# A change to a kernel

A Trainium2 kernel in raw Bass. Each change is traced through the code before it is run; then its result is given, and at the end why.

## The inputs

From the reference program:

~~~python
D_MODEL = 1024
BATCH = 1
SEQ = 1024
DEPTH = 2
DEC_BATCH = 8
DEC_SEQ = 1
PAST_LEN = 4096
PAGE_SIZE = 128
HEAD_DIM = 64
N_RET_HEADS = 4
N_MLSTM_HEADS = 4
N_GDN_HEADS = 4
N_NSA_HEADS = 4
D_RET = N_RET_HEADS * HEAD_DIM
D_MLSTM = N_MLSTM_HEADS * HEAD_DIM
D_GDN = N_GDN_HEADS * HEAD_DIM
D_NSA = N_NSA_HEADS * HEAD_DIM
D_MIX = D_RET + D_MLSTM + D_GDN + D_NSA
CHUNK = 64
GDN_CONV = 4
NSA_KV_ROWS = 6
NSA_CACHE_ROWS = 4
CMP_STRIDE = 16
CMP_LEN = 2 * CMP_STRIDE
SLC_BLOCK = 64
SLC_TOPK = 16
WINDOW = 512
Q_BLOCK = 128
T5_BUCKETS = 32
T5_MAX_DIST = 1024
ROPE_BASE = 10000.0
D_FF = 2816
FFN_CONV = 3
EPS = 1e-6
IN_WIDTHS = (D_RET, D_RET, D_RET, D_RET,
             D_MLSTM, D_MLSTM, D_MLSTM, N_MLSTM_HEADS, N_MLSTM_HEADS, D_MLSTM,
             3 * D_GDN, N_GDN_HEADS, N_GDN_HEADS, D_GDN,
             D_NSA, NSA_KV_ROWS * HEAD_DIM, 3 * N_NSA_HEADS)
D_IN = sum(IN_WIDTHS)
IN_SPLITS = tuple(int(s) for s in np.cumsum(IN_WIDTHS)[:-1])
~~~

The reference program's inputs, by name, type and shape:

~~~text
x_prompt: float32 [1, 1024, 1024]
x_sample: float32 [8, 1, 1024]
cache_nsa_kv: float32 [2, 320, 128, 4, 64]
cache_swa_kv: float32 [2, 8, 512, 2, 64]
state_ret: float32 [2, 8, 4, 64, 64]
state_mlstm_C: float32 [2, 8, 4, 64, 64]
state_mlstm_n: float32 [2, 8, 4, 64]
state_mlstm_m: float32 [2, 8, 4]
state_gdn: float32 [2, 8, 4, 64, 64]
state_gdn_conv: float32 [2, 8, 3, 768]
state_ffn_conv: float32 [2, 8, 2, 2816]
page_table: int32 [8, 32]
rel_bias: float32 [32, 4]
norm_pre_mix: float32 [2, 1024]
w_in: float32 [2, 1024, 3740]
mlstm_b_i: float32 [2, 4]
mlstm_b_f: float32 [2, 4]
gdn_conv_w: float32 [2, 4, 768]
gdn_A_log: float32 [2, 4]
gdn_dt_bias: float32 [2, 4]
nsa_cmp_pe: float32 [2, 32, 2, 64]
nsa_cmp_w: float32 [2, 2, 32, 64, 64]
ret_norm: float32 [2, 256]
mlstm_norm: float32 [2, 256]
gdn_norm: float32 [2, 256]
w_out: float32 [2, 1024, 1024]
norm_post_mix: float32 [2, 1024]
norm_pre_ffn: float32 [2, 1024]
w_ffn_gate: float32 [2, 1024, 2816]
w_ffn_up: float32 [2, 1024, 2816]
ffn_conv_w: float32 [2, 3, 2816]
w_ffn_down: float32 [2, 2816, 1024]
norm_post_ffn: float32 [2, 1024]
~~~

## The kernel

This version passes the check below. Parts that the changes do not touch are left out, as marked.

~~~python
import math
from contextlib import ExitStack
import numpy as np
import concourse.bass as bass
from concourse import mybir
F32 = mybir.dt.float32
F32R = mybir.dt.float32r
I32 = mybir.dt.int32
ALU = mybir.AluOpType
ACT = mybir.ActivationFunctionType
AX = mybir.AxisListType
ds = bass.ds
P = 128
D = 1024
KD = D // P
SEQ = 1024
NB = 8
DEPTH = 2
NT = SEQ // P
# ... lines 20 to 22 left out
XROWS = ROWS + 3 * P
PADROWS = 8
# ... lines 25 to 31 left out
HD = 64
H = 4
# ... lines 34 to 42 left out
NQ, NKV, NG = 3088, 3344, 3728
# ... lines 44 to 76 left out
def program(nc, io):
    with ExitStack() as ctx:
        kit = Kit(nc, ctx)
        S = kit.sem
        def sb(c, name, shape, dt=F32):
            return c.enter_context(nc.sbuf_tensor(name, shape, dt))
        ps = ctx.enter_context(nc.psum_tensor("ps", [P, 8, 512], F32))
        ident = sb(ctx, "ident", [P, P])
        mhalf = sb(ctx, "mhalf", [P, 16])
        zrow = sb(ctx, "zrow", [P, 1024])
        x_cur = nc.dram_tensor("x_cur", (XROWS, D), F32, kind="Internal").ap()
        z = nc.dram_tensor("z", (PADROWS + ROWS, DIN), F32, kind="Internal").ap()
        y_mix = nc.dram_tensor("y_mix", (XROWS, D), F32, kind="Internal").ap()
# ... lines 90 to 93 left out
        page_in = [ctx.enter_context(nc.semaphore(f"page_in{k}")) for k in range(NHALF)]
# ... lines 95 to 98 left out
            def _(dve):
                link = Link(dve, S("v"))
                link(nc.vector.memset(zrow[:], 0.0))
                link(nc.vector.memset(mhalf[:], -0.5), S("zeroed"))
# ... lines 103 to 140 left out
            def _(sp):
                st = Loads(sp, S("st"))
                st(io["y_prompt"][0], x_cur[0:SEQ, :])
                st(io["y_sample"][:, 0, :], x_cur[SEQ:TOK, :])
                st.all_in()
# ... lines 146 to 148 left out
    nc, S, ps, z, ident, mhalf, x_cur = kit.nc, kit.sem, env["ps"], env["z"], env["ident"], env["mhalf"], env["x_cur"]
    V, A, G_ = nc.vector, nc.scalar, nc.gpsimd
# ... lines 151 to 158 left out
        def sb(name, shape, dt=F32):
            return c.enter_context(nc.sbuf_tensor(name, shape, dt))
# ... lines 161 to 235 left out
                def turn(t):
                    pe.wait_ge(S("x_normed"), t + 1)
                    if t:
                        pe.wait_ge(S("h_ready"), t)
                    for k in range(KD):
                        m = nc.tensor.transpose(ps[:, 6 + k // 4, (k % 4) * P:(k % 4) * P + P], xn[:, t % 2, k * P:k * P + P], ident[:])
                    m.then_inc(S("turned"), 1)
# ... lines 243 to 394 left out
def project_out(kit, env, io, l, h_hi, h_lo):
    nc, S, ps, ident, mhalf = kit.nc, kit.sem, env["ps"], env["ident"], env["mhalf"]
    x_cur, y_mix = env["x_cur"], env["y_mix"]
    V, A = nc.vector, nc.scalar
    with ExitStack() as c:
        def sb(name, shape, dt=F32):
            return c.enter_context(nc.sbuf_tensor(name, shape, dt))
# ... lines 402 to 421 left out
        with nc.Block(no_gpsimd_drain=True) as b:
# ... lines 423 to 498 left out
            def _(act):
# ... lines 500 to 513 left out
                def x_square(t):
                    act.wait_ge(S("x2_ready"), t + 1)
                    A.activation(xn[:, t % 2], xt[:, t % 3], ACT.Square, scale=1.0 / 32.0,
                                 accum_out=stat(3, t)).then_inc(S("x_squared"), 1)
# ... lines 518 to 534 left out
            def _(pool):
                for t in range(TT):
                    for j, (added, done) in enumerate((("y_eps", "y_rms"), ("x_eps", "x_rms"))):
                        pool.wait_ge(S(added), t + 1)
                        nc.gpsimd.tensor_tensor(stat(3 * j + 2, t), stat(3 * j + 1, t), mhalf[:, 0:1], ALU.pow).then_inc(S(done), 1)
# ... lines 540 to 595 left out
    nc, S, ps, ident, f_all = kit.nc, kit.sem, env["ps"], env["ident"], env["f_all"]
    with ExitStack() as c:
        def sb(name, shape, dt=F32):
            return c.enter_context(nc.sbuf_tensor(name, shape, dt))
# ... lines 600 to 728 left out
def ffn_down(kit, env, io, l):
    nc, S, ps, mhalf, x_cur, f_all = kit.nc, kit.sem, env["ps"], env["mhalf"], env["x_cur"], env["f_all"]
    V, A = nc.vector, nc.scalar
# ... lines 732 to 736 left out
    with ExitStack() as c:
        def sb(name, shape, dt=F32):
            return c.enter_context(nc.sbuf_tensor(name, shape, dt))
# ... lines 740 to 760 left out
        def sums(t):
            q = 2 * (t % G)
            return ps[0:height(t), q:q + 2, :].rearrange("p a n -> p (a n)")
        with nc.Block(no_gpsimd_drain=True) as b:
# ... lines 765 to 790 left out
            def _(pe):
                for s in range(STEPS):
# ... lines 793 to 795 left out
                    for i in range(G):
# ... lines 797 to 801 left out
                        for half in range(2):
                            out, part = ps[0:n, 2 * i + half, :], slice(half * 512, half * 512 + 512)
# ... lines 804 to 810 left out
            def _(act):
# ... lines 812 to 819 left out
                def square(t):
# ... lines 821 to 824 left out
                    A.activation(junk[0:n], y[0:n, t % G], ACT.Square, scale=1.0 / 32.0,
                                 accum_out=ss[0:n, 0, t:t + 1]).then_inc(S("y_squared"), 1)
# ... lines 827 to 834 left out
            def _(pool):
                for t in range(TT):
                    n = height(t)
                    pool.wait_ge(S("y_eps"), t + 1)
                    nc.gpsimd.tensor_tensor(ss[0:n, 2, t:t + 1], ss[0:n, 1, t:t + 1], mhalf[0:n, 0:1], ALU.pow).then_inc(S("y_rms"), 1)
            @b.vector
            def _(dve):
# ... lines 842 to 851 left out
                def take(t):
                    wait_sums(dve, t)
                    if t >= G:
                        dve.wait_ge(S("x2_ready"), t - G + 1)
                    V.tensor_copy(y[0:height(t), t % G], sums(t)).then_inc(S("y_taken"), 1)
# ... lines 857 to 882 left out
        def sb(name, shape):
            return ctx.enter_context(nc.sbuf_tensor(name, shape, F32))
# ... lines 885 to 905 left out
class PromptTiles:
    def __init__(self, nc, ctx, states):
        def sb(name, *shape):
            return ctx.enter_context(nc.sbuf_tensor("r_" + name, [P, *shape], F32))
        self.Sret, self.Caug, self.Sgdn, self.mprev = states.Sret, states.Caug, states.Sgdn, states.mprev
        self.zq, self.vr, self.vm, self.gz = sb("zq", 2, 4, 256), sb("vr", 2, 256), sb("vm", 2, H, HD + 1), sb("gz", 2, 3, 256)
# ... lines 912 to 935 left out
    def col(self, i, t):
# ... lines 937 to 942 left out
    S, z = kit.sem, env["z"]
# ... lines 944 to 1004 left out
    nc, S, mhalf = kit.nc, kit.sem, env["mhalf"]
    G_ = nc.gpsimd
    link = Link(pool, S("p"))
# ... lines 1008 to 1015 left out
def prompt_tensor(kit, env, R, pe):
    nc, S, ps, ident = kit.nc, kit.sem, env["ps"], env["ident"]
    T = nc.tensor
    def turn(kind, t, parts):
        number = turn_number(kind, t)
        if number > 1:
            pe.wait_ge(S("turn_read"), number - 1)
        for i, src in enumerate(parts):
            m = T.transpose(ps[:, 2, i * P:i * P + P], src, ident[:])
        m.then_inc(S("turned"), 1)
# ... lines 1026 to 1183 left out
def prompt_scalar(kit, env, R, act):
    nc, S, ps = kit.nc, kit.sem, env["ps"]
    A = nc.scalar
    link = Link(act, S("a"))
# ... lines 1188 to 1193 left out
    def head_sums(j, t, done):
        if t:
            act.wait_ge(S(done), t)
        for h in range(H):
            m = A.activation(R.sqj[:, j * H + h, :], R.o3[:, t % 2, j, h, :], ACT.Square, scale=0.125,
                             accum_out=R.ss12[:, t % 2, j * H + h:j * H + h + 1])
# ... lines 1200 to 1284 left out
def prompt_vector(kit, env, R, dve):
    nc, S, ps, ident = kit.nc, kit.sem, env["ps"], env["ident"]
    V = nc.vector
    link = Link(dve, S("v"))
# ... lines 1289 to 1304 left out
    def bias(j):
# ... lines 1306 to 1325 left out
    link(V.tensor_tensor(qa[:, CROW], qa[:, IC], qa[:, BC], ALU.subtract), S("cols"))
# ... lines 1327 to 1359 left out
    for t in range(-1, NT + 1):
# ... lines 1361 to 1378 left out
        if prep:
            dve.wait_ge(S(f"heads_in{qo}"), 48 * (n // 2 + 1))
            zr = R.zq[:, qo, 0:2].rearrange("p a (h d) -> p (a h) d", d=HD).rearrange("p h (w d) -> p (h w) d", w=2)
# ... lines 1382 to 1447 left out
        if prep:
            dve.wait_ge(S("scores"), n + 1)
# ... lines 1450 to 1491 left out
            def _(sp):
                prompt_sync(kit, env, io, l, R, sp, beside)
            @b.gpsimd
            def _(pool):
                prompt_pool(kit, env, R, pool)
            @b.tensor
            def _(pe):
                prompt_tensor(kit, env, R, pe)
            @b.scalar
            def _(act):
                prompt_scalar(kit, env, R, act)
            @b.vector
            def _(dve):
                prompt_vector(kit, env, R, dve)
# ... lines 1506 to 1519 left out
def sample_heads(ld, io, z, dst, a, groups, pitch=256):
    s0 = PADROWS + SEQ
    for h in range(H):
        src = z[s0:s0 + NB, a + h * HD:a + h * HD + pitch * (groups - 1) + HD] if groups == 1 else \
# ... lines 1524 to 1528 left out
        def sb(name, shape):
            return ctx.enter_context(nc.sbuf_tensor(name, shape, F32))
# ... lines 1531 to 1586 left out
def recurrent_sample(kit, env, io, l, data, pd):
    nc, S, ps, ident, mhalf, kept = kit.nc, kit.sem, env["ps"], env["ident"], env["mhalf"], env["kept"]
    V, A = nc.vector, nc.scalar
# ... lines 1590 to 1596 left out
    with ExitStack() as c:
        def sb(name, shape):
            return c.enter_context(nc.sbuf_tensor(name, shape, F32))
# ... lines 1600 to 1607 left out
        scale = sb("d_scale", [P, 3])
        part = sb("d_part", [P, 4, HD])
# ... lines 1610 to 1616 left out
        col = sb("d_col", [R, 25])
# ... lines 1618 to 1620 left out
        with nc.Block() as b:
            @b.sync
            def _(sp):
                for x in prompt_loads(kit, env, io, l, pd, sp):
                    x.all_in()
            @b.tensor
            def _(pe):
# ... lines 1628 to 1632 left out
                def collect(i, bank):
                    nc.tensor.matmul(ps[0:R, bank, 0:HD], repT[:], part[:, i], start=True, stop=True).then_inc(S("collected"), 1)
# ... lines 1635 to 1643 left out
                def outputs():
                    pe.wait_ge(S("g_out"), 1)
                    collect(2, 3)
                    pe.wait_ge(S("r_read"), 1)
                    pe.wait_ge(S("m_out"), 1)
                    collect(3, 7)
# ... lines 1650 to 1653 left out
            def _(pool):
                nc.gpsimd.memset(pd.wb[:], 0.0).then_inc(S("wb_zero"), 1)
                pool.wait_ge(S("g_squares"), 1)
                nc.gpsimd.tensor_tensor(cc(RR, 2), cc(SS, 2), mhalf[0:R, 0:2], ALU.pow).then_inc(S("g_r"), 1)
                pool.wait_ge(S("squares"), 1)
                nc.gpsimd.tensor_tensor(cc(RR3, 3), cc(SS3, 3), mhalf[0:R, 0:3], ALU.pow).then_inc(S("r_ready"), 1)
# ... lines 1660 to 1679 left out
            def _(dve):
# ... lines 1681 to 1765 left out
                link(V.scalar_tensor_tensor(ml[:].rearrange("p d e -> p (d e)"), ml[:].rearrange("p d e -> p (d e)"), scale[:, 1:2],
# ... lines 1767 to 1774 left out
                link(V.reciprocal(cc(DEN), cc(DEN)))
# ... lines 1776 to 1785 left out
                link(V.tensor_tensor(y[:], o3[:], cc(RR3, 3).unsqueeze(2).to_broadcast([R, 3, HD]), ALU.mult))
# ... lines 1787 to 1793 left out
    nc, S, ps = kit.nc, kit.sem, env["ps"]
    V, A = nc.vector, nc.scalar
    with ExitStack() as c:
        def sb(name, shape):
            return c.enter_context(nc.sbuf_tensor(name, shape, F32))
# ... lines 1799 to 1804 left out
            def _(sp):
                ld = Loads(sp, S("ld"))
                ld(rel[0:32, :], io["rel_bias"])
                ld(oneh[:], io["c_onehot"])
                sp.wait_ge(S("rows_ready"), H)
                ld(env["wdist"].rearrange("h p n -> p h n"), rows_sb[:])
                ld.all_in()
            @b.vector
            def _(dve):
                link = Link(dve, S("v"))
                link(V.memset(relb[:], 1.0))
                dve.wait_ge(S("ld"), 32)
                link(V.tensor_copy(relb[0:32], bc(rel[0:32, :], H, [32, H, P])), S("rel_ready"))
                for h in range(H):
                    dve.wait_ge(S("looked_up"), h + 1)
                    link(V.tensor_copy(rows_sb[:, h, :].rearrange("p (a n) -> p a n", a=4), ps[:, 0:4, 0:TWC // 4]), S("rows_ready"))
            @b.tensor
            def _(pe):
                pe.wait_ge(S("rel_ready"), 1)
                for h in range(H):
                    if h:
                        pe.wait_ge(S("rows_ready"), h)
                    for a in range(4):
                        m = nc.tensor.matmul(ps[:, a, 0:TWC // 4], relb[:, h, :], oneh[:, a * (TWC // 4):(a + 1) * (TWC // 4)],
                                             start=True, stop=True)
                    m.then_inc(S("looked_up"), 1)
        kit.clear()
class PromptData:
    def __init__(self, nc, ctx, wb, peadd):
# ... lines 1834 to 1842 stand in the diff
        self.ng = sb("p_ng", [P, NT, H, 3])
        self.T = sb("p_T", [P, H, SEQ])
        self.TW = sb("p_TW", [P, H, WIN + P])
        self.valid = sb("p_valid", [P, NT])
# ... lines 1847 to 1853 stand in the diff
NC = SEQ // 16 - 1
def prompt_loads(kit, env, io, l, pd, sp):
    S, z = kit.sem, env["z"]
    zr = z[PADROWS:PADROWS + SEQ, :]
    ld = Loads(sp, S("p_ld"))
    ld(pd.zk[:], zr[:, NKV:NKV + 384].rearrange("(t p) n -> p t n", p=P))
    pin = Loads(sp, S("pe_in"))
    pin(pd.pe_in[:], io["nsa_cmp_pe"][ds(l, 1)].rearrange("a j c d -> (a j) (c d)"))
    sp.wait_ge(S("wb_zero"), 1)
    lw = Loads(sp, S("wb_in"))
# ... lines 1864 to 1870 stand in the diff
    for h in range(H):
        base = h * P * TWC + P - 1
        ld2(pd.T[:, h, :], bass.AP(wt, base, [[TWC - 1, P], [1, SEQ]]))
        ld2(pd.TW[:, h, :], bass.AP(wt, base + TL, [[TWC - 1, P], [1, WIN + P]]))
    ld2(pd.valid[:], io["c_valid"])
    return (ld, ldq, pin, lw, ld2)
def prompt_turns_pe(kit, env, pd, pe, between):
    nc, S, ps, ident = kit.nc, kit.sem, env["ps"], env["ident"]
    pe.wait_ge(S("p_ld"), 16)
    g = 0
    for kind in range(3 + H):
        for half in range(2):
# ... lines 1883 to 1887 left out
            if g >= 3:
                pe.wait_ge(S("p_read"), g - 2)
            for i in range(4):
                t = 4 * half + i
                if kind == 0:
# ... lines 1893 to 1902 stand in the diff
    pe.wait_ge(S("peT"), 1)
    pe.wait_ge(S("wb_in"), 32)
    for j in range(32):
        m = nc.tensor.matmul(ps[:, 4, 0:NC + 2], pd.wb[:, j, :], pd.cT[:, j:j + 16 * (NC + 1) + 1:16],
                             start=(j == 0), stop=(j == 31))
    m.then_inc(S("compressed"), 1)
    between[-2]()
    pe.wait_ge(S("kc"), 1)
    nc.tensor.transpose(ps[0:64, 5, 0:P], pd.kc[:], ident[:]).then_inc(S("vc_turned"), 1)
def prompt_turns_act(kit, env, pd, act):
    nc, S, ps = kit.nc, kit.sem, env["ps"]
    g = 0
# ... lines 1915 to 1927 stand in the diff
def prompt_turns_dve(kit, env, pd, dve, link):
    nc, S, ps = kit.nc, kit.sem, env["ps"]
    V = nc.vector
    dve.wait_ge(S("ng_exp"), 1)
    link(V.tensor_scalar(pd.ng[:], pd.ng[:], 1.0, None, ALU.add))
    link(V.reciprocal(pd.ng[:], pd.ng[:]))
    dve.wait_ge(S("vc_turned"), 1)
    link(V.tensor_copy(pd.vc[:], ps[0:64, 5, HD:P]))
def prompt_keys_dve(kit, env, pd, dve, link):
    S, ps = kit.sem, env["ps"]
    V = kit.nc.vector
    dve.wait_ge(S("compressed"), 1)
    link(V.memset(pd.kc[:], 0.0))
    link(V.tensor_copy(pd.peadd[:], ps[:, 4, NC + 1:NC + 2]))
    link(V.tensor_scalar(pd.kc[:, 0:NC], ps[:, 4, 0:NC], pd.peadd[:, 0:1], None, ALU.add), S("kc"))
# ... lines 1943 to 1964 stand in the diff
        def sb(name, shape):
# ... lines 1966 to 2124 stand in the diff
                    x.all_in()
        kit.clear()
SL, SCM, SWN, SNW = 0, PAST, PAST + 256, PAST + 256 + WIN
NDEC = SNW + 8
NSLOT = 33
# ... lines 2130 to 2133 left out
        def sb(name, shape, dt=F32):
            return ctx.enter_context(nc.sbuf_tensor(name, shape, dt))
# ... lines 2136 to 2142 left out
def sample_tables(kit, env, io, tabs):
    nc, S, ps, ident = kit.nc, kit.sem, env["ps"], env["ident"]
    V = nc.vector
    with ExitStack() as c:
        def sb(name, shape, dt=F32):
            return c.enter_context(nc.sbuf_tensor(name, shape, dt))
# ... lines 2149 to 2151 left out
        part = sb("t_part", [P, 1], I32)
        low3 = sb("t_low3", [P, 1], I32)
        with nc.Block() as b:
            @b.sync
            def _(sp):
                ld = Loads(sp, S("ld"))
                for g in range(16):
                    ld(ptab[8 * g:8 * g + 8, :], io["page_table"].rearrange("b (t g) -> g (b t)", g=16)[g]
                       .partition_broadcast(8), slow=True)
                ld(rel[0:32, :], io["rel_bias"])
                ld(oneh[:], io["c_onehot_dec"])
                ld.all_in()
            @b.gpsimd
            def _(pool):
                nc.gpsimd.iota(part[:], [[0, 1]], base=0, channel_multiplier=1).then_inc(S("numbered"), 1)
            @b.vector
            def _(dve):
# ... lines 2169 to 2171 left out
                link(V.tensor_copy(tabs.spread[:], ident[0:32, 0:32].unsqueeze(2).to_broadcast([32, 32, 4])), S("rel_ready"))
                dve.wait_ge(S("ld"), 16 * 18)
                dve.wait_ge(S("numbered"), 1)
                link(V.tensor_scalar(low3[:], part[:], 7, None, ALU.bitwise_and))
                link(V.tensor_scalar(ptab[:], ptab[:], 8, None, ALU.mult))
                link(V.tensor_tensor(tabs.rows[:, 0, :], ptab[:], low3[:].to_broadcast([P, 2 * NB]), ALU.add))
# ... lines 2178 to 2184 left out
            def _(pe):
                pe.wait_ge(S("ld"), 16 * 18)
                pe.wait_ge(S("rel_ready"), 1)
                for j in range(32):
                    a = SL + (j // 16) * 2048 + j % 16
                    nc.tensor.matmul(ps[:, 0, j * H:j * H + H], oneh[:, a:a + 16 * 127 + 1:16], rel[:], start=True, stop=True)
                for j in range(4):
                    a = SWN + j
                    nc.tensor.matmul(ps[:, 0, 128 + j * H:128 + j * H + H], oneh[:, a:a + 4 * 127 + 1:4], rel[:], start=True, stop=True)
                nc.tensor.matmul(ps[0:1, 0, 160:160 + H], oneh[:, SNW:SNW + 1], rel[:], start=True, stop=True)
                nc.tensor.matmul(ps[0:H, 1, 0:256], rel[:], oneh[:, SCM:SCM + 256],
                                 start=True, stop=True).then_inc(S("looked_up"), 1)
        kit.clear()
def nsa_sample(kit, env, io, l):
    nc, S, ps, ident, tabs = kit.nc, kit.sem, env["ps"], env["ident"], env["tabs"]
    z, y_mix, page_in = env["z"], env["y_mix"], env["page_in"]
    V, A, G_ = nc.vector, nc.scalar, nc.gpsimd
# ... lines 2202 to 2204 left out
    with ExitStack() as c:
        def sb(name, shape, dt=F32):
            return c.enter_context(nc.sbuf_tensor(name, shape, dt))
# ... lines 2208 to 2210 left out
        kT = sb("e_kT", [P, 4, 4, 2, P])
# ... lines 2212 to 2220 left out
        ng = sb("e_ng", [H, NB, 3])
# ... lines 2222 to 2235 left out
        mx = sb("e_mx", [P, H * NB])
# ... lines 2237 to 2249 left out
        zq = flat_kT[0:NB, 3072:3724]
# ... lines 2251 to 2257 left out
        with nc.Block() as b:
            @b.sync
            def _(sp):
# ... lines 2261 to 2276 left out
                sp.wait_ge(S("y_ready"), 1)
# ... lines 2278 to 2317 left out
            def _(pe):
                def keys(n):
# ... lines 2320 to 2322 left out
                    if n >= 2:
                        pe.wait_ge(S("kT"), 2 * (n - 1))
# ... lines 2325 to 2328 left out
                def scores(n):
                    bb, jg = n // QTR, n % QTR
                    pe.wait_ge(S("kT"), 2 * n + 2)
# ... lines 2332 to 2345 left out
                def cmp_rows(bb):
                    pe.wait_ge(S("s_read"), bb + 1)
                    pe.wait_ge(S("taken"), bb + 1)
# ... lines 2349 to 2379 left out
                def turn_max(bb):
                    pe.wait_ge(S("s_mx"), bb + 1)
                    nc.tensor.transpose(ps[0:H, 6, 0:P], mx[:, 0:H], ident[:]).then_inc(S("mx_turned"), 1)
# ... lines 2383 to 2385 left out
                def values(bb):
                    pe.wait_ge(S("s_exp"), bb + 1)
                    for s in range(32):
                        nc.tensor.matmul(ps[0:H, 6, 0:HD], ss[:, bb, s, :], half_batch(bb, s // 16)[:, s % 16, 192:256], start=(s == 0), stop=False)
                    nc.tensor.matmul(ps[0:H, 6, 0:HD], ss[0:1, bb, 32, :], vnew[:, bb, 0, :], start=False, stop=True).then_inc(S("s_pv"), 1)
                    pe.wait_ge(S("s_sums"), bb + 1)
                    nc.tensor.matmul(ps[0:H, 6, HD:HD + 1], mx[:, 0:H], tabs.ones[:, 0:1], start=True, stop=True).then_inc(S("s_out"), 1)
# ... lines 2393 to 2397 left out
                def window(i):
                    if i == 0:
                        pe.wait_ge(S("w_mx"), 1)
                        nc.tensor.transpose(ps[0:32, 6, 0:P], mx[:], ident[:]).then_inc(S("wmx_turned"), 1)
# ... lines 2402 to 2452 left out
                nc.tensor.matmul(ps[:, 6, 0:32], tabs.ones[0:HD, :], mx[0:HD, :], start=True, stop=True).then_inc(S("qpe_summed"), 1)
# ... lines 2454 to 2498 left out
                m.then_inc(S("c_summed"), 1)
# ... lines 2500 to 2505 left out
            def _(act):
                def keys(n):
                    for T in range(2):
# ... lines 2509 to 2511 left out
                        A.activation(kT[:, n % 4, :, T, :], ps[:, 2 * (n % 2) + T, :].rearrange("p (j n) -> p j n", j=4),
                                     ACT.Copy).then_inc(S("kT"), 1)
                def score_rows(bb):
# ... lines 2515 to 2517 left out
                    A.activation(srow[:], ps[0:MS, 4 + bb % 2, 0:256], ACT.Copy).then_inc(S("s_rows"), 1)
                def cmp_exp(bb):
                    act.wait_ge(S("c_max"), bb + 1)
                    A.activation(scm[:], scm[:], ACT.Exp, bias=st[0:H, 1:2], accum_out=st[0:H, 2:3]).then_inc(S("c_exp"), 1)
                def slc_exp(bb):
                    act.wait_ge(S("s_shifted"), bb + 1)
                    A.activation(ss[:, bb], ss[:, bb], ACT.Exp).then_inc(S("s_exp"), 1)
                def value_rows(bb):
# ... lines 2526 to 2528 left out
                    A.activation(us[:], ps[0:64, 7, :], ACT.Copy).then_inc(S("u_rows"), 1)
                act.wait_ge(S("win_in"), 16)
                A.activation(wst.rearrange("p b (j d) -> p b j d", j=4), win[:, :, :, 0:HD], ACT.Copy).then_inc(S("w_staged"), 1)
                act.wait_ge(S("new_in"), 16 * 3)
                A.activation(ng[:], ng[:], ACT.Exp, scale=-1.0).then_inc(S("gexp"), 1)
                for k in range(2):
                    act.wait_ge(S("w_turned"), k + 1)
                    A.activation(wT[:, 8 * k:8 * k + 8].rearrange("p a n -> p (a n)"), ps[:, 4 + k, :], ACT.Copy).then_inc(S("wT"), 1)
# ... lines 2537 to 2539 left out
                for r in range(2):
                    act.wait_ge(S("wq_summed"), r + 1)
                    for a in range(2):
                        src = ps[0:HD, 5 + 2 * r, :].rearrange("p (i b a h) -> p a i b h", i=8, b=NB, a=2)[:, a]
# ... lines 2544 to 2569 left out
            def _(dve):
# ... lines 2571 to 2578 left out
                def take(bb):
                    dve.wait_ge(S("s_turned"), bb + 1)
                    t3 = ps[:, 4 + bb % 2, 0:2 * MS].rearrange("p (t c) -> p t c", t=2)
                    link(V.tensor_tensor(ss[:, bb, 0:32, :].rearrange("p (t j) h -> p t (j h)", t=2), t3[:, :, 2 * H:MS],
                                         tabs.slc[:].rearrange("p (t j) h -> p t (j h)", t=2), ALU.add))
                    link(V.tensor_tensor(sc[:].rearrange("p r t h -> p t r h"), t3[:, :, 0:2 * H].rearrange("p t (r h) -> p t r h", r=2),
                                         qpe[:, bb].unsqueeze(1).to_broadcast([P, 2, 2, H]), ALU.add), S("s_read"))
# ... lines 2586 to 2621 left out
                def value_cols(bb):
                    dve.wait_ge(S("u_turned"), bb + 1)
                    for half in range(2):
                        src = ps[:, 7, 0:256].rearrange("p (c f n) -> p c f n", c=4, f=2)[:, :, half, 0:2 * H].rearrange("p c (r h) -> p c r h", r=2)
# ... lines 2626 to 2633 left out
                    link(V.scalar_tensor_tensor(y[:, bb], ps[0:H, 6, 0:HD], den[:, bb, 0:1], y[:, bb], ALU.mult, ALU.add), S("taken"))
# ... lines 2635 to 2708 left out
                link(V.tensor_tensor(y[:], y[:], yb[:], ALU.add), S("y_ready"))
# ... lines 2710 to 2721 left out
        pd = PromptData(kit.nc, c, wb, peadd)
# ... lines 2723 to 2799 left out
    return tuple(r.results[0][name] for name, _ in OUTS)
~~~

## The check

Each version is built for the chip and then run in the instruction-level simulator with its race detector on. The run must end, and the outputs must be finite and agree with the reference within bounds. A version can fail by a data race, a semaphore race, a deadlock, NaN or inf, wrong values, a read of memory that it has not written, or a refusal by the build. The simulator fills memory that was never written with NaN and refuses most reads of bytes that still belong to an earlier tile. The race detector takes semaphore waits and drains, with what follows from them, as order. Queue order serves between TensorE's matmuls and transposes, except in the row-tile case below; on another engine it does not order a compute instruction's write after an earlier compute instruction's read, whatever the distance. It also counts as data races, when nothing orders them, two engines on one PSUM bank and 32-partition quadrant, reads included; two matmuls from different row tiles of one tiling mode into one bank and quadrant; and two Pool instructions in which different Q7 cores both read or both write the same 16 partitions, the cores being counted from each operand's start partition. A wait on an engine's compute instruction covers its earlier compute instructions. Most reads of SBUF or PSUM bytes last written under another tensor's name are refused, padding included.

## Change 1, to the kernel above

~~~diff
--- before.py
+++ after.py
@@ -1834,9 +1834,8 @@
         def sb(name, shape):
             return ctx.enter_context(nc.sbuf_tensor(name, shape, F32))
         self.nc, self.wb, self.peadd = nc, wb, peadd
-        self.kTs = sb("p_kTs", [HD, SEQ])
-        self.kTw = sb("p_kTw", [HD, SEQ])
-        self.qT = sb("p_qT", [HD, H, SEQ])
+        self.kT = sb("p_kT", [P, SEQ])
+        self.qT = sb("p_qT", [P, H, SEQ])
         self.kc = sb("p_kc", [P, 64])
         self.vc = sb("p_vc", [64, HD])
         self.zk = sb("p_zk", [P, NT, 384])
@@ -1847,7 +1846,7 @@
     def scratch(self, ctx):
         def sb(name, shape):
             return ctx.enter_context(self.nc.sbuf_tensor(name, shape, F32))
-        self.zq = sb("p_zq", [P, NT, 256])
+        self.zq = sb("p_zq", [P, NT, 320])
         self.cT = sb("p_cT", [P, SEQ + 32])
         self.pe_in = sb("cw_pe", [32, P])
 CW, CC = SEQ, SEQ + 640
@@ -1864,7 +1863,8 @@
     for cc in range(2):
         lw(pd.wb[cc * HD:cc * HD + HD, :, cc * HD:cc * HD + HD], io["nsa_cmp_w"][ds(l, 1), cc].rearrange("a j d e -> d (a j) e"))
     ldq = Loads(sp, S("q_ld"))
-    ldq(pd.zq[:], zr[:, NQ:NQ + 256].rearrange("(t p) n -> p t n", p=P))
+    ldq(pd.zq[:, :, 0:256], zr[:, NQ:NQ + 256].rearrange("(t p) n -> p t n", p=P))
+    ldq(pd.zq[:, :, 256:320], zr[:, NQ:NQ + HD].rearrange("(t p) n -> p t n", p=P))
     ld2 = Loads(sp, S("p_ld2"))
     ld2(pd.ng[:].rearrange("p t h b -> p t (h b)"), zr[:, NG:NG + 12].rearrange("(t p) n -> p t n", p=P))
     wt = env["wdist"].tensor
@@ -1893,10 +1893,10 @@
                     m = nc.tensor.transpose(ps[:, g % 3, i * P:i * P + P], pd.zk[:, t, 0:P], ident[:])
                 else:
                     if kind == 3 and i == 0:
-                        pe.wait_ge(S("q_ld"), 16)
-                    src = pd.zk[:, t, P:P + HD] if kind == 1 else pd.zk[:, t, 256:256 + HD] if kind == 2 else \
-                        pd.zq[:, t, (kind - 3) * HD:(kind - 2) * HD]
-                    m = nc.tensor.transpose(ps[0:HD, g % 3, i * P:i * P + P], src, ident[:])
+                        pe.wait_ge(S("q_ld"), 32)
+                    src = pd.zk[:, t, HD:HD + P] if kind == 1 else pd.zk[:, t, 256:256 + P] if kind == 2 else \
+                        pd.zq[:, t, (kind - 3) * HD:(kind - 1) * HD]
+                    m = nc.tensor.transpose(ps[:, g % 3, i * P:i * P + P], src, ident[:])
             m.then_inc(S("p_turned"), 1)
             g += 1
     between[-1]()
@@ -1915,13 +1915,13 @@
     for kind in range(3 + H):
         for half in range(2):
             cols = slice(512 * half, 512 * half + 512)
-            dst, n = (pd.cT[:, cols], P) if kind == 0 else (pd.kTs[:, cols], HD) if kind == 1 else \
-                (pd.kTw[:, cols], HD) if kind == 2 else (pd.qT[:, kind - 3, cols], HD)
+            part = slice(HD, P) if kind == 1 else slice(0, HD) if kind == 2 else slice(0, P)
+            dst = pd.cT[:, cols] if kind == 0 else pd.kT[part, cols] if kind <= 2 else pd.qT[:, kind - 3, cols]
             if g == 6:
                 act.wait_ge(S("pe_turned"), 1)
                 nc.scalar.activation(pd.cT[:, SEQ:SEQ + 32], ps[:, 5, 0:32], ACT.Copy).then_inc(S("peT"), 1)
             act.wait_ge(S("p_turned"), g + 1)
-            nc.scalar.activation(dst, ps[0:n, g % 3, :], ACT.Copy, scale=0.125 if kind >= 3 else 1.0).then_inc(S("p_read"), 1)
+            nc.scalar.activation(dst, ps[part, g % 3, :], ACT.Copy, scale=0.125 if kind >= 3 else 1.0).then_inc(S("p_read"), 1)
             g += 1
     act.wait_ge(S("p_ld2"), 16 * 10)
     nc.scalar.activation(pd.ng[:], pd.ng[:], ACT.Exp, scale=-1.0).then_inc(S("ng_exp"), 1)
@@ -1943,22 +1943,32 @@
 def nsa_prompt(kit, env, io, l, pd, data, states):
     nc, S, ps, ident, y_mix = kit.nc, kit.sem, env["ps"], env["ident"], env["y_mix"]
     V, A = nc.vector, nc.scalar
-    kTs, kTw, qT, kc, vc, zk, ng, T, TW, valid = pd.kTs, pd.kTw, pd.qT, pd.kc, pd.vc, pd.zk, pd.ng, pd.T, pd.TW, pd.valid
+    kT, qT, kc, vc, zk, ng, T, TW, valid = pd.kT, pd.qT, pd.kc, pd.vc, pd.zk, pd.ng, pd.T, pd.TW, pd.valid
     WT = WIN // P
-    def span(t):
+    ORDER = tuple(range(NT))
+    def span(k):
+        t = ORDER[k]
         nk = (t + 1) * P
         w0 = max(0, t - WT) * P
-        return nk, w0, nk - w0, 8 * t + 7
-    def blocks(t):
-        nk, w0, nw, ncm = span(t)
-        return [(CC, ncm, vc[0:ncm, :])] + [(i * P, P, zk[:, i, 192:256]) for i in range(t + 1)] + \
-            [(CW + i * P, P, zk[:, w0 // P + i, 320:384]) for i in range(nw // P)]
+        return t, nk, w0, nk - w0, 8 * t + 7
+    def blocks(k):
+        t, nk, w0, nw, ncm = span(k)
+        pairs = []
+        for i in range(t + 1):
+            pairs.append((i * P, P, zk[:, i, 192:256], "s", i == 0, i == t))
+            if i < nw // P:
+                pairs.append((CW + i * P, P, zk[:, w0 // P + i, 320:384], "w", i == 0, i == nw // P - 1))
+        return [(CC, ncm, vc[0:ncm, :], "c", True, True)] + pairs
     first = [0]
-    for t in range(NT):
-        first.append(first[-1] + len(blocks(t)) + 1)
-    def quarter(t, h):
-        n = first[t + 1] - first[t]
-        return range(first[t] + n * h // 4, first[t] + n * (h + 1) // 4)
+    for k in range(NT):
+        first.append(first[-1] + len(blocks(k)) + 2)
+    def units(k):
+        return 1 + len(blocks(k)) // 2
+    def unit(k, j):
+        return range(0, 1) if j == 0 else range(2 * j - 1, min(2 * j + 1, len(blocks(k))))
+    def quarter(k, h):
+        n = units(k) + 1
+        return range(n * h // 4, n * (h + 1) // 4)
     def taken(eng, g):
         eng.wait_ge(S("even" if g % 2 == 0 else "odd"), g // 2 + 1)
     with ExitStack() as c:
@@ -1966,159 +1976,173 @@
             return c.enter_context(nc.sbuf_tensor(name, shape, F32))
         s = sb("p_s", [P, 2, H, CC + 64])
         pT = sb("p_pT", [P, 4, 512])
-        yT = sb("p_yT", [HD, 512])
-        y = sb("p_y", [P, 2, 256])
+        yT = sb("p_yT", [P, 512])
+        ycT = sb("p_ycT", [HD, 512])
+        ysw = sb("p_ysw", [P, H, 2, HD])
+        y = sb("p_y", [P, 2, H, HD])
         mx = sb("p_mx", [P, 2, H, 3])
         neg = sb("p_neg", [P, 2, H, 3])
         sums = sb("p_sums", [P, 2, H, 3])
-        scl = sb("p_scl", [P, 2, H, 3])
+        scl = sb("p_scl", [P, H, 3])
         with nc.Block(no_gpsimd_drain=True) as b:
             @b.tensor
             def _(pe):
-                def scores(t, h):
-                    nk, w0, nw, ncm = span(t)
-                    if t or h:
-                        pe.wait_ge(S("s_taken"), 4 * t + h)
-                    q = qT[:, h, t * P:t * P + P]
-                    for n0 in range(0, nk, 512):
-                        n = min(512, nk - n0)
-                        nc.tensor.matmul(ps[:, n0 // 512, 0:n], q, kTs[:, n0:n0 + n], start=True, stop=True)
+                def scores(k, h):
+                    t, nk, w0, nw, ncm = span(k)
+                    if k or h:
+                        pe.wait_ge(S("s_taken"), 4 * k + h)
+                    qw = qT[0:HD, h, t * P:t * P + P]
+                    qs = qT[HD:P, (h - 1) % H, t * P:t * P + P]
+                    n = min(512, nk)
+                    nc.tensor.matmul(ps[:, 0, 0:n], qs, kT[HD:P, 0:n], start=True, stop=True)
                     n = min(512, nw)
-                    nc.tensor.matmul(ps[:, 2, 0:n], q, kTw[:, w0:w0 + n], start=True, stop=True)
+                    nc.tensor.matmul(ps[:, 2, 0:n], qw, kT[0:HD, w0:w0 + n], start=True, stop=True)
+                    if nk > 512:
+                        nc.tensor.matmul(ps[:, 1, 0:nk - 512], qs, kT[HD:P, 512:nk], start=True, stop=True)
                     if nw > 512:
-                        nc.tensor.matmul(ps[:, 3, 0:P], q, kTw[:, w0 + 512:w0 + nw], start=True, stop=True)
-                    nc.tensor.matmul(ps[:, 3, P:P + ncm], q, kc[0:HD, 0:ncm], start=True, stop=True).then_inc(S("scored"), 1)
-                def values(t, i):
-                    g = first[t] + i
-                    bl = blocks(t)
-                    col, n, v = bl[i]
-                    taken(pe, g)
-                    m = nc.tensor.matmul(ps[0:HD, 6 + t % 2, :], v, pT[0:n, g % 4, :], start=(i == 0), stop=(i == len(bl) - 1))
-                    if i == len(bl) - 1:
-                        m.then_inc(S("y_summed"), 1)
-                def turn(t, i):
-                    g = first[t] + i
-                    bl = blocks(t)
-                    if g >= 2:
-                        taken(pe, g - 2)
-                    if i == len(bl):
-                        pe.wait_ge(S("yT"), t + 1)
+                        nc.tensor.matmul(ps[:, 3, 0:P], qw, kT[0:HD, w0 + 512:w0 + nw], start=True, stop=True)
+                    nc.tensor.matmul(ps[:, 3, P:P + ncm], qw, kc[0:HD, 0:ncm], start=True, stop=True).then_inc(S("scored"), 1)
+                def turns(k, j):
+                    bl = blocks(k)
+                    for i in unit(k, j):
+                        g = first[k] + i
+                        if g >= 2:
+                            taken(pe, g - 2)
+                        if i == 0:
+                            pe.wait_ge(S("exped"), 4 * k + 4)
+                        col, n = bl[i][:2]
                         for h in range(H):
-                            m = nc.tensor.transpose(ps[:, 4 + g % 2, h * HD:h * HD + HD], yT[:, h * P:h * P + P], ident[0:HD, 0:HD])
-                    else:
+                            m = nc.tensor.transpose(ps[0:n, 4 + g % 2, h * P:h * P + P], s[:, k % 2, h, col:col + n], ident[:])
+                        m.then_inc(S("turned"), 1)
+                def values(k, j):
+                    bl = blocks(k)
+                    for i in unit(k, j):
+                        g = first[k] + i
+                        col, n, v, kind, start, stop = bl[i]
+                        taken(pe, g)
+                        dst = ps[0:HD, 7, :] if kind == "c" else ps[0:HD, 6, :] if kind == "s" else ps[HD:P, 6, :]
+                        m = nc.tensor.matmul(dst, v, pT[0:n, g % 4, :], start=start, stop=stop)
                         if i == 0:
-                            pe.wait_ge(S("scaled"), 4 * t + 4)
-                        col, n, v = bl[i]
-                        for h in range(H):
-                            m = nc.tensor.transpose(ps[0:n, 4 + g % 2, h * P:h * P + P], s[:, t % 2, h, col:col + n], ident[:])
+                            m.then_inc(S("c_summed"), 1)
+                        if i == len(bl) - 1:
+                            m.then_inc(S("y_summed"), 1)
+                def outputs(k):
+                    g = first[k + 1] - 2
+                    taken(pe, g - 2)
+                    pe.wait_ge(S("ycT"), k + 1)
+                    for h in range(H):
+                        m = nc.tensor.transpose(ps[:, 4 + g % 2, h * HD:h * HD + HD], ycT[:, h * P:h * P + P], ident[0:HD, 0:HD])
+                    m.then_inc(S("turned"), 1)
+                    taken(pe, g - 1)
+                    pe.wait_ge(S("yT"), k + 1)
+                    for h in range(H):
+                        m = nc.tensor.transpose(ps[:, 4 + (g + 1) % 2, h * P:h * P + P], yT[:, h * P:h * P + P], ident[:])
                     m.then_inc(S("turned"), 1)
                 for h in range(H):
                     scores(0, h)
-                for t in range(NT):
-                    nb = len(blocks(t))
+                for k in range(NT):
                     for h in range(H):
-                        if t + 1 < NT:
-                            scores(t + 1, h)
-                        for g in quarter(t, h):
-                            i = g - first[t]
-                            if i < nb:
-                                turn(t, i)
-                            if 0 < i:
-                                values(t, i - 1)
-                            if i == nb:
-                                turn(t, i)
+                        if k + 1 < NT:
+                            scores(k + 1, h)
+                        if k and h == 0:
+                            outputs(k - 1)
+                        for j in quarter(k, h):
+                            if j < units(k):
+                                turns(k, j)
+                            if j:
+                                values(k, j - 1)
+                outputs(NT - 1)
             @b.vector
             def _(dve):
                 link = Link(dve, S("v"))
-                def take(t, h):
-                    nk, w0, nw, ncm = span(t)
-                    dve.wait_ge(S("scored"), 4 * t + h + 1)
-                    if t >= 2 and h == 0:
-                        dve.wait_ge(S("turned"), first[t - 1])
-                    row, k = s[:, t % 2, h], t % 2
+                def take(k, h):
+                    t, nk, w0, nw, ncm = span(k)
+                    dve.wait_ge(S("scored"), 4 * k + h + 1)
+                    if k >= 2 and h == 0:
+                        dve.wait_ge(S("turned"), first[k - 1] - 2)
+                    row = s[:, k % 2, h]
                     flat = ps[:, 0:4, :].rearrange("p a n -> p (a n)")
                     co = 927 - P * t
                     parts = ((CC, 1664, ncm, T[:, h, co:co + 16 * (ncm - 1) + 1:16]), (0, 0, nk, T[:, h, SEQ - nk:SEQ]),
                              (CW, 1024, nw, TW[:, h, WIN + P - nw:WIN + P]))
                     for br, (a, pa, n, bias) in enumerate(parts):
-                        link(V.tensor_tensor_reduce(row[:, a:a + n], flat[:, pa:pa + n], bias, 1.0, -3.0e38, ALU.add, ALU.max, mx[:, k, h, br:br + 1]),
+                        link(V.tensor_tensor_reduce(row[:, a:a + n], flat[:, pa:pa + n], bias, 1.0, -3.0e38, ALU.add, ALU.max, mx[:, k % 2, h, br:br + 1]),
                              S("s_taken") if br == 2 else None)
-                    link(V.tensor_scalar(neg[:, k, h, :], mx[:, k, h, :], -1.0, None, ALU.mult), S("maxed"))
-                def scale(t, h):
-                    nk, w0, nw, ncm = span(t)
-                    dve.wait_ge(S("exped"), 4 * t + h + 1)
-                    k = t % 2
-                    link(V.reciprocal(scl[:, k, h, :], sums[:, k, h, :]))
-                    link(V.tensor_tensor(scl[:, k, h, :], scl[:, k, h, :], ng[:, t, h, :], ALU.mult))
-                    link(V.tensor_tensor(scl[:, k, h, 0:1], scl[:, k, h, 0:1], valid[:, t:t + 1], ALU.mult), S("scales"))
-                def copies(t, h):
-                    bl = blocks(t)
-                    for g in quarter(t, h):
-                        i = g - first[t]
-                        if i == len(bl):
-                            dve.wait_ge(S("turned"), g + 1)
-                            if t >= 2:
-                                dve.wait_ge(S(f"y_stored{t % 2}"), 16 * (t // 2))
-                            link(V.tensor_copy(y[:, t % 2, :], ps[:, 4 + g % 2, 0:256]), S("odd" if g % 2 else "even"))
-                        elif g % 2 == 1:
-                            dve.wait_ge(S("turned"), g + 1)
-                            n = bl[i][1]
-                            link(V.tensor_copy(pT[0:n, g % 4, :], ps[0:n, 4 + g % 2, :]), S("odd"))
+                    link(V.tensor_scalar(neg[:, k % 2, h, :], mx[:, k % 2, h, :], -1.0, None, ALU.mult), S("maxed"))
+                def copies(k, h):
+                    bl = blocks(k)
+                    for j in quarter(k, h):
+                        for i in (unit(k, j) if j < units(k) else ()):
+                            g = first[k] + i
+                            if g % 2 == 1:
+                                dve.wait_ge(S("turned"), g + 1)
+                                n = bl[i][1]
+                                link(V.tensor_copy(pT[0:n, g % 4, :], ps[0:n, 4 + g % 2, :]), S("odd"))
+                def outputs(k):
+                    t, g = ORDER[k], first[k + 1] - 2
+                    dve.wait_ge(S("exped"), 4 * k + 4)
+                    link(V.reciprocal(scl[:], sums[:, k % 2]))
+                    link(V.tensor_tensor(scl[:], scl[:], ng[:, t], ALU.mult))
+                    link(V.tensor_scalar(scl[:, :, 0:1], scl[:, :, 0:1], valid[:, t:t + 1], None, ALU.mult))
+                    if k >= 2:
+                        dve.wait_ge(S(f"y_stored{k % 2}"), 16 * (k // 2))
+                    yk = y[:, k % 2]
+                    dve.wait_ge(S("turned"), g + 1)
+                    link(V.tensor_tensor(yk, ps[:, 4 + g % 2, 0:256].rearrange("p (h d) -> p h d", h=H),
+                                         scl[:, :, 0:1].to_broadcast([P, H, HD]), ALU.mult), S("odd" if g % 2 else "even"))
+                    g += 1
+                    dve.wait_ge(S("turned"), g + 1)
+                    link(V.tensor_tensor(ysw[:], ps[:, 4 + g % 2, :].rearrange("p (h a d) -> p h a d", h=H, a=2),
+                                         scl[:, :, 1:3].unsqueeze(3).to_broadcast([P, H, 2, HD]), ALU.mult), S("odd" if g % 2 else "even"))
+                    link(V.tensor_tensor(yk, yk, ysw[:, :, 0], ALU.add))
+                    link(V.tensor_tensor(yk, yk, ysw[:, :, 1], ALU.add), S("y_ready"))
                 for h in range(H):
                     take(0, h)
-                    scale(0, h)
-                for t in range(NT):
+                for k in range(NT):
                     for h in range(H):
-                        if t + 1 < NT:
-                            take(t + 1, h)
-                        copies(t, h)
-                        if t + 1 < NT:
-                            scale(t + 1, h)
-            @b.gpsimd
-            def _(pool):
-                for t in range(NT):
-                    nk, w0, nw, ncm = span(t)
-                    k = t % 2
-                    for h in range(H):
-                        pool.wait_ge(S("scales"), 4 * t + h + 1)
-                        for br, (a, n) in enumerate(((CC, ncm), (0, nk), (CW, nw))):
-                            m = nc.gpsimd.tensor_scalar(s[:, k, h, a:a + n], s[:, k, h, a:a + n], scl[:, k, h, br:br + 1], None, ALU.mult)
-                        m.then_inc(S("scaled"), 1)
+                        if k + 1 < NT:
+                            take(k + 1, h)
+                        if k and h == 0:
+                            outputs(k - 1)
+                        copies(k, h)
+                outputs(NT - 1)
             @b.scalar
             def _(act):
-                def exps(t, h):
-                    nk, w0, nw, ncm = span(t)
-                    act.wait_ge(S("maxed"), 4 * t + h + 1)
-                    k = t % 2
+                def exps(k, h):
+                    t, nk, w0, nw, ncm = span(k)
+                    act.wait_ge(S("maxed"), 4 * k + h + 1)
                     for br, (a, n) in enumerate(((CC, ncm), (0, nk), (CW, nw))):
-                        m = A.activation(s[:, k, h, a:a + n], s[:, k, h, a:a + n], ACT.Exp, bias=neg[:, k, h, br:br + 1],
-                                         accum_out=sums[:, k, h, br:br + 1])
+                        m = A.activation(s[:, k % 2, h, a:a + n], s[:, k % 2, h, a:a + n], ACT.Exp, bias=neg[:, k % 2, h, br:br + 1],
+                                         accum_out=sums[:, k % 2, h, br:br + 1])
                     m.then_inc(S("exped"), 1)
-                def copies(t, h):
-                    bl = blocks(t)
-                    for g in quarter(t, h):
-                        i = g - first[t]
-                        if i == len(bl):
-                            act.wait_ge(S("y_summed"), t + 1)
-                            A.activation(yT[:], ps[0:HD, 6 + t % 2, :], ACT.Copy).then_inc(S("yT"), 1)
-                        elif g % 2 == 0:
-                            act.wait_ge(S("turned"), g + 1)
-                            n = bl[i][1]
-                            A.activation(pT[0:n, g % 4, :], ps[0:n, 4 + g % 2, :], ACT.Copy).then_inc(S("even"), 1)
+                def copies(k, h):
+                    bl = blocks(k)
+                    for j in quarter(k, h):
+                        for i in (unit(k, j) if j < units(k) else ()):
+                            g = first[k] + i
+                            if g % 2 == 0:
+                                act.wait_ge(S("turned"), g + 1)
+                                n = bl[i][1]
+                                A.activation(pT[0:n, g % 4, :], ps[0:n, 4 + g % 2, :], ACT.Copy).then_inc(S("even"), 1)
+                        if j == 1:
+                            act.wait_ge(S("c_summed"), k + 1)
+                            A.activation(ycT[:], ps[0:HD, 7, :], ACT.Copy).then_inc(S("ycT"), 1)
+                        if j == units(k):
+                            act.wait_ge(S("y_summed"), k + 1)
+                            A.activation(yT[:], ps[:, 6, :], ACT.Copy).then_inc(S("yT"), 1)
                 for h in range(H):
                     exps(0, h)
-                for t in range(NT):
+                for k in range(NT):
                     for h in range(H):
-                        if t + 1 < NT:
-                            exps(t + 1, h)
-                        copies(t, h)
+                        if k + 1 < NT:
+                            exps(k + 1, h)
+                        copies(k, h)
             @b.sync
             def _(sp):
                 stored = (data.store(kit, io, env["y_mix"], l, sp), states.store(kit, io, l, sp), copy_states(kit, io, env["z"], l, sp))
-                for t in range(NT):
-                    g = first[t + 1] - 1
-                    taken(sp, g)
-                    sp.dma_start(y_mix[t * P:t * P + P, 768:1024], y[:, t % 2, :]).then_inc(S(f"y_stored{t % 2}"), 16)
+                for k, t in enumerate(ORDER):
+                    sp.wait_ge(S("y_ready"), k + 1)
+                    sp.dma_start(y_mix[t * P:t * P + P, 768:1024], y[:, k % 2].rearrange("p h d -> p (h d)")).then_inc(S(f"y_stored{k % 2}"), 16)
                 for k in range(2):
                     sp.wait_ge(S(f"y_stored{k}"), 16 * (NT // 2))
                 for x in stored:
~~~

### Trace

1. The diff, hunk by hunk.
 - `PromptData`: `kTs`/`kTw` [64,SEQ] become `kT` [P,SEQ]; `qT` takes 128 partitions.
 - `scratch`: `zq` grows to 320 columns.
 - `prompt_loads`: a second `ldq` DMA, so `q_ld` reaches 32.
 - `prompt_turns_pe`: the `zk` and `zq` turns are all 128 wide, on banks g%3.
 - `prompt_turns_act`: the copies pick a partition half through `part`.
 - `nsa_prompt` helpers: `blocks` interleaves s and w entries; two output slots per tile; `units`, `quarter`.
 - Buffers: `ycT` and `ysw` are new, `scl` loses its double buffer, `y` is reshaped.
 - PE: scores from two row halves, values into banks 6 and 7, `outputs` on banks 4/5.
 - DVE: `scale` is dropped, `outputs` added. The Pool block is removed, with `scales` and `scaled`.
 - ACT: new copies to `ycT` and `yT`. Sync: waits `y_ready`.

2. Turned operands. Kind 1 turns `zk[:, t, HD:HD+P]`, columns 64..191, so partitions 64..127 hold 128..191, the old `kTs` source. Kind 2 turns 256..383, and partitions 0..63 hold the old `kTw` source. Kind 3+h turns zq columns 64h..64h+127; for h=3 the upper half is 256..319, which the second `ldq` fills from NQ..NQ+63, head 0. `qs` uses slot `(h - 1) % H`, whose upper half is head h; h=0 takes slot 3, head 0. The PE waits 32 on `q_ld`, the sum of both DMAs. Contents and first writes are correct.

3. Space per partition: `kT` saves 4096 bytes and `zq` adds 2048; in `nsa_prompt`, `ycT` adds 2048 and `ysw` adds 2048, with `scl` 48 bytes smaller. The growth is near nil.

4. Scores and row tiles. Do two row tiles meet in one bank? Banks 0 and 1 are written only by `qs` (rows 64..127), banks 2 and 3 only by `qw` (rows 0..63). The next head waits `s_taken` at 4k+h, which DVE raises after reading all branches. No bank is shared.

5. Values. "s" goes to `ps[0:HD, 6, :]` and "w" to `ps[HD:P, 6, :]`, with both groups open at once. The Trainium skill's PSUM page states that a first matmul clears bits only over the bank times the quadrants it writes, so quadrants 0-1 and 2-3 are independent. "c" has bank 7. Reuse: c of k+1 is issued after `outputs(k)`, which waits `ycT` and `yT` at k+1, so ACT has read banks 7 and 6. That closes it.

6. Counts. Block counts are 3 at t=0, 11 at t=4, 12 at t=5 and 14 at t=7; units are 2, 6, 7 and 8. For 12, unit 6 is range(11,12); for 14, unit 7 is range(13,14). All blocks are covered. At k=0, `quarter` gives (), (0), (1), (2) over three steps. `first[1]` is 5: g=0,1,2 are blocks, 3 and 4 outputs.

7. Slots of `pT`. Unit 2 writes f+3 and f+4, and f+4 shares a slot with f. The order on PE is turns(1), values(0), turns(2), and the copy waits `turned` of f+4, which covers values(0). Bank 4+g%2 is reused after `taken(pe, g - 2)`. Closed.

8. Do `even` increments from both ACT and DVE race? At g=4 DVE raises `even`. ACT raised it for g=2, and PE's `taken(pe, g - 1)` in `outputs` for the second slot (g base 3, so g-1=2) precedes the turn DVE waits for. ACT's next even is g=6, whose turn waits taken(4). The increments are ordered.

9. Deadlock. At iteration 1 DVE's `take(2,0)` waits scored 9; PE's `scores(2,0)` comes before `outputs(0)` there and needs s_taken 8, raised in iteration 0. `outputs(0)` on PE needs `ycT` and `yT`, both issued by ACT in iteration 0: `ycT` at j=1 after values(0,0), `yT` at j=2 after y_summed. No cycle appears.

10. The removed `scale` also read `sums`, so its successor needs the same question: who may overwrite `sums[:, k % 2]` before `outputs(k)` reads it? The read is `link(V.reciprocal(scl[:], sums[:, k % 2]))`, covering all four heads. The writer is ACT's `exps(k + 2, h)`, with `accum_out=sums[:, k % 2, h, br:br + 1]`, the same half since (k+2)%2 equals k%2.
 - ACT's only wait is `act.wait_ge(S("maxed"), 4 * k + h + 1)`; for tile 2, head 0 it is 9.
 - DVE in iteration 1, h=0 runs `take(k + 1, h)`, that is take(2,0), whose last instruction raises `maxed` to 9. Only after it comes `outputs(k - 1)`, that is outputs(0), with the reciprocal of `sums[:, 0]`.
 - So maxed 9 frees ACT to write `sums[:, 0, 0, 0]` while DVE's read of `sums[:, 0, 0, :]` comes later in DVE's own queue.

11. Does another wait close this? ACT's earlier instruction waits are `c_summed`, `y_summed` and `turned` for tile 0's blocks; none follows outputs(0) on DVE. DVE's `exped` wait in outputs(0) is 4, satisfied by tile 0 and not by later writes. The take(2,0) wait on `turned` at first[1]-2=3 concerns `s`, not `sums`. In the old code `scale(t + 1)` ran in iteration t, before take(t+2), so the later `maxed` covered the read; the new placement loses that. A middle trip, iteration 4, has the same shape: take(5,0) raises maxed 21, outputs(3) reads `sums[:, 1]`, and exps(5,0) writes `sums[:, 1, 0, :]`. At iteration 7 there is no take, so the last one is clean. The two accesses stay unordered for k=0..5.

12. Other hazards: `y` reuse waits `y_stored` 16*(k//2); `ysw` and `scl` are DVE-only under `link`; `ycT` is rewritten after c of k+1, which PE issues after reading it in `outputs(k)`. `yT` is similar through `y_summed`. These close.

13. Forecast. The values would usually still be right, since a small reciprocal probably finishes before ACT's first accumulator write, but the order is absent on every schedule and the race detector takes only waits and drains as order. The failure expected first is a data race on `p_sums`, between DVE's reciprocal in `outputs(0)` and ACT's Exp accumulator for tile 2, head 0.

Verdict before the run: it fails with a data race (chance of passing: 5 in 100).

### Result

The version failed with a data race.

~~~text
RaceCondition: Single-core race (core 0)
READ(p_sums) without proper synchronization with prior op WRITE(p_sums) which is Activation instruction #678, but this READ is only synchronized with Activation instructions through #672.
Prior Instruction I-9719 : ACT Activation wait:S[maxed]>=9 out=[dt.float32@p_s_set+1664:[[13824, 128], [1, 23]], dt.float32@p_sums_set:[[24, 128], [1, 1]]] in=[dt.float32@p_s_set+1664:[[13824, 128], [1, 23]], dt.float32@p_neg_set:[[24, 128], [1, 1]], 1, 0] func=ActivationFunctionType.Exp 
Current Instruction I-9215 : DVE Reciprocal wait:S[exped]>=4 out=[dt.float32@p_scl_set:[[12, 128], [1, 12]]] in=[dt.float32@p_sums_set:[[24, 128], [1, 12]]]  update:S[v]++1
~~~

## Trying a fix

Steps 10 and 11 found this: I-9719, the tile 2 Exp (Activation #678, `maxed` >= 9), writes `p_sums` unordered with Reciprocal I-9215, covered only through #672. The read must precede `take(k + 1, 0)`; hoisting just the scale computation leaves the output turns where they stand.

~~~diff
--- before.py
+++ after.py
@@ -2079,10 +2079,12 @@
                                 n = bl[i][1]
                                 link(V.tensor_copy(pT[0:n, g % 4, :], ps[0:n, 4 + g % 2, :]), S("odd"))
-                def outputs(k):
-                    t, g = ORDER[k], first[k + 1] - 2
+                def scales(k):
+                    t = ORDER[k]
                     dve.wait_ge(S("exped"), 4 * k + 4)
                     link(V.reciprocal(scl[:], sums[:, k % 2]))
                     link(V.tensor_tensor(scl[:], scl[:], ng[:, t], ALU.mult))
                     link(V.tensor_scalar(scl[:, :, 0:1], scl[:, :, 0:1], valid[:, t:t + 1], None, ALU.mult))
+                def outputs(k):
+                    g = first[k + 1] - 2
                     if k >= 2:
                         dve.wait_ge(S(f"y_stored{k % 2}"), 16 * (k // 2))
@@ -2101,4 +2103,6 @@
                 for k in range(NT):
                     for h in range(H):
+                        if k and h == 0:
+                            scales(k - 1)
                         if k + 1 < NT:
                             take(k + 1, h)
@@ -2106,4 +2110,5 @@
                             outputs(k - 1)
                         copies(k, h)
+                scales(NT - 1)
                 outputs(NT - 1)
             @b.scalar
~~~

The reciprocal of tile k now precedes the DVE instruction that raises `maxed` for tile k+2, so ACT's wait covers the read. The `exped` wait of 4k+4 concerns Exps issued an iteration earlier, so no cycle arises. The single `scl` is refilled only after the previous `outputs` under `link`. No count or space total changes. The remaining risk is a second fault that the first hid, such as in row tiles or the split bank 6. Chance of passing: 85 in 100.

The patched version failed with a data race.

~~~text
RaceCondition: Single-core race (core 0)
READ(p_ysw) without proper synchronization with prior op WRITE(p_ysw) which is DVE instruction #886, but this READ is only synchronized with DVE instructions through #885.
Prior Instruction I-9225 : DVE TensorTensor wait:S[turned]>=5 out=[dt.float32@p_ysw_set:[[512, 128], [1, 512]]] in=[dt.float32@ps_set+2048:[[4096, 128], [1, 512]], dt.float32@p_scl_set+1:[[12, 128], [3, 4], [1, 2], [0, 64]]] op=AluOpType.mult  update:S[even]++1
Current Instruction I-9227 : DVE TensorTensor wait:S[even]>=1 out=[dt.float32@p_y_set:[[512, 128], [1, 256]]] in=[dt.float32@p_y_set:[[512, 128], [1, 256]], dt.float32@p_ysw_set:[[512, 128], [128, 4], [1, 64]]] op=AluOpType.add  update:S[v]++1
~~~

### A second try, on top of the first

The `p_sums` race is gone; another that it hid now shows. I-9225 writes `p_ysw` at slot 4 and raises `even`, yet I-9227, the add reading it, waits only for `even` >= 1. ACT already raised `even` for slots 0 and 2, so DVE's own increment is the third. `Link`, body left out, likely counts only its own increments. Change 1's `link(V.tensor_tensor(ysw[:], ...))` with `S("even")` therefore gives no order in tiles 0, 2, 4 and 5, whose second slots 4, 20, 44 and 58 are even. The add needs the full count, g // 2 + 1, which `taken(dve, g)` supplies. Where the first slot is even, the following `odd` wait counts DVE increments only and covers it. Keeping `link` preserves its `odd` count.

~~~diff
--- before.py
+++ after.py
@@ -2097,4 +2097,5 @@
                     link(V.tensor_tensor(ysw[:], ps[:, 4 + g % 2, :].rearrange("p (h a d) -> p h a d", h=H, a=2),
                                          scl[:, :, 1:3].unsqueeze(3).to_broadcast([P, H, 2, HD]), ALU.mult), S("odd" if g % 2 else "even"))
+                    taken(dve, g)
                     link(V.tensor_tensor(yk, yk, ysw[:, :, 0], ALU.add))
                     link(V.tensor_tensor(yk, yk, ysw[:, :, 1], ALU.add), S("y_ready"))
~~~

For slot 4 the new wait is `even` >= 3, reached only with DVE's own increment, so both adds follow the `p_ysw` write. ACT's earlier even copies are complete before PE turns the slot, so the wait can end. The next even increment comes after PE's own `taken` of this slot, so no semaphore race should arise. A third hidden fault elsewhere remains possible, and the left-out `Link` body adds slight doubt. Chance of passing: 87 in 100.

The patched version passed the check.

The run confirms both edits together in the simulator, the moved scale instructions and the added wait; the patched version was not run on a chip. It cures both faults; for the second, `taken(dve, g)` waits for DVE's own write. Three scale instructions now stand ahead of `take(k + 1, 0)`. Try 1's "Exps issued an iteration earlier" is wrong: ACT issues them two iterations earlier, tile 0's before the loop. `Link`'s counting remains an inference.

## Why change 1 failed

First fault: the deciding rule is the check's own, that only waits and drains order two engines, and that a wait on a compute instruction covers the engine's earlier compute ones. Before the change, `scale(t + 1, h)` ran in iteration t, before `take(t + 2, h)`, so `maxed` covered the read.

A chip would be exposed too: the Trainium skill's overview says engines run in parallel and that unsynchronised access to one memory is a real hazard. An early Exp gives tile 0, head 0 a foreign denominator; that was not run on a chip.

Second fault: by the check's rule, queue order does not serve between two DVE instructions, so a read after a write needs a wait that covers that write, such as one on its own increment or on that of a later DVE instruction, or a drain. Where two engines raise the semaphore, the count must be one that cannot be reached without that increment. Before the change the output slot was one `tensor_copy` into `y`, which no DVE instruction read; the sync engine waited for it with `taken(sp, g)`, the full count.

The trace in hindsight. The forecast was right about the fault expected first. Step 10 decided it, and step 11 rightly found no other wait. The recounts agree: blocks 3, 11, 12 and 14, units 2, 6, 7 and 8, `first[1]` 5, `maxed` 21 for `take(5,0)`, and the hazard for k=0 to 5, head 0 alone, since `take(k + 2, 1)` follows `outputs(k)`.

Step 12 missed the second fault. It closed `ysw` with "DVE-only under `link`", but the wait that stood before the add was met by ACT's increments of `even`. Step 8 had already seen that both engines raise `even`, but asked only whether the increments race, not what a wait on them proves.

Step 13's "probably finishes before ACT's first accumulator write" is a guess, and the message lists the write as the prior op. `Link`'s lines are left out; the `p_sums` finding does not need them, while the reason for the low count on `even` rests on them. The pass of the patched version shows, for the simulator, no further fault in the lines that steps 2 to 9 examined.

To carry over. When a consumer of a reused buffer slot is moved later in a software-pipelined loop, check that the semaphore which frees the slot's next writer is still raised after that consumer on its own engine, or that another wait orders the two. Where two engines raise one semaphore, check that the count waited for cannot be reached without the increment that the wait is meant to cover.
